# A change to a kernel

A Trainium2 kernel in raw Bass. Each change is traced through the code before it is run; then its result is given, and at the end why.

## The inputs

From the reference program:

~~~python
D_MODEL = 1024
BATCH = 1
SEQ = 256
DEPTH = 1
DEC_BATCH = 1
DEC_SEQ = 32
PAST_LEN = 512
CHUNK = 64
MIX_WIDTH = D_MODEL
GLA_HEADS = 4
GLA_VALUE_WIDTH = MIX_WIDTH // 2
GLA_KEY_WIDTH = GLA_VALUE_WIDTH // 2
GLA_HEAD_K = GLA_KEY_WIDTH // GLA_HEADS
GLA_HEAD_V = GLA_VALUE_WIDTH // GLA_HEADS
GLA_LOW_RANK = 16
GLA_GATE_NORMALIZER = 16.0
FOX_WIDTH = MIX_WIDTH - GLA_VALUE_WIDTH
FOX_HEAD_DIM = 64
FOX_HEADS = FOX_WIDTH // FOX_HEAD_DIM
FOX_Q_BLOCK = 128
IN_WIDTH = 2 * GLA_KEY_WIDTH + 2 * GLA_VALUE_WIDTH + GLA_LOW_RANK + 3 * FOX_WIDTH + FOX_HEADS
N_EXPERTS = 64
N_GROUPS = 8
TOPK_GROUPS = 4
TOP_K = 8
D_EXPERT = 256
D_SHARED = 256
ROUTED_SCALE = 2.5
EXPERT_BLOCK = 256
NORM_EPS = 1e-6
kernel_name = 'gla_fox_moe_adaln_stream_step'
_drawn_inputs = setup_inputs
def setup_inputs(seed: int = 0) -> dict:
    key = jax.random.key(seed)
    ks = jax.random.split(key, 32)
    def nrm(k, shape, s):
        return jax.random.normal(k, shape, jnp.float32) * s
    nl, d = DEPTH, D_MODEL
    return {
        'x_prompt': nrm(ks[0], (BATCH, SEQ, d), 1.0),
        'x_sample': nrm(ks[1], (DEC_BATCH, DEC_SEQ, d), 1.0),
        'state_gla': nrm(ks[2], (nl, DEC_BATCH, GLA_HEADS, GLA_HEAD_K, GLA_HEAD_V), 1.0),
        'cache_fox_k': nrm(ks[3], (nl, DEC_BATCH, PAST_LEN, FOX_HEADS, FOX_HEAD_DIM), 1.0),
        'cache_fox_v': nrm(ks[4], (nl, DEC_BATCH, PAST_LEN, FOX_HEADS, FOX_HEAD_DIM), 1.0),
        'cache_fox_logf': jax.nn.log_sigmoid(3.0 + nrm(ks[5], (nl, DEC_BATCH, PAST_LEN, FOX_HEADS), 1.0)),
        'c_prompt': nrm(ks[6], (BATCH, d), 1.0),
        'c_sample': nrm(ks[7], (DEC_BATCH, d), 1.0),
        'w_ada': nrm(ks[8], (nl, d, 6 * d), 0.5 * d ** -0.5),
        'b_ada': nrm(ks[9], (nl, 6 * d), 0.02),
        'g_norm_mix': 1.0 + nrm(ks[10], (nl, d), 0.05),
        'g_norm_ffn': 1.0 + nrm(ks[11], (nl, d), 0.05),
        'w_in': nrm(ks[12], (nl, d, IN_WIDTH), d ** -0.5),
        'w_gla_gk2': nrm(ks[13], (nl, GLA_LOW_RANK, GLA_KEY_WIDTH), GLA_LOW_RANK ** -0.5),
        'b_gla_gk': nrm(ks[14], (nl, GLA_KEY_WIDTH), 0.02),
        'g_gla_out': 1.0 + nrm(ks[15], (nl, GLA_HEAD_V), 0.05),
        'b_fox_f': jax.random.uniform(ks[16], (nl, FOX_HEADS), jnp.float32, 1.0, 5.0),
        'g_fox_out': 1.0 + nrm(ks[17], (nl, FOX_WIDTH), 0.05),
        'w_out': nrm(ks[18], (nl, MIX_WIDTH, d), MIX_WIDTH ** -0.5),
        'w_router': nrm(ks[19], (nl, d, N_EXPERTS), d ** -0.5),
        'b_router': nrm(ks[20], (nl, N_EXPERTS), 0.01),
        'w_exp_gate': nrm(ks[21], (nl, N_EXPERTS, d, D_EXPERT), d ** -0.5),
        'w_exp_up': nrm(ks[22], (nl, N_EXPERTS, d, D_EXPERT), d ** -0.5),
        'w_exp_down': nrm(ks[23], (nl, N_EXPERTS, D_EXPERT, d), D_EXPERT ** -0.5),
        'w_sh_gate': nrm(ks[24], (nl, d, D_SHARED), d ** -0.5),
        'w_sh_up': nrm(ks[25], (nl, d, D_SHARED), d ** -0.5),
        'w_sh_down': nrm(ks[26], (nl, D_SHARED, d), D_SHARED ** -0.5),
        'g_final': 1.0 + nrm(ks[27], (d,), 0.05),
    }
def setup_inputs(seed=0):
    import zlib
    import numpy as np
    out = dict(_drawn_inputs(seed))
    spreads = {}
    factors = {'cache_fox_logf': 2.96, 'b_gla_gk': 4.904, 'g_gla_out': 2.952, 'g_fox_out': 3.51}
    for name, (base, spread) in spreads.items():
        noise = np.random.default_rng([zlib.crc32(name.encode()), seed]).standard_normal(out[name].shape)
        drawn = base * np.exp(spread * noise) if base else spread * noise
        out[name] = jnp.asarray(drawn.astype(out[name].dtype))
    for name, factor in factors.items():
        out[name] = (out[name] * factor).astype(out[name].dtype)
    return out
~~~

## The kernel

This version passes the check below. Parts that the changes do not touch are left out, as marked.

~~~python
from contextlib import ExitStack
import concourse.bass as bass
from concourse import mybir
ALU = mybir.AluOpType
ACT = mybir.ActivationFunctionType
AX = mybir.AxisListType.X
F32 = mybir.dt.float32
BF16 = mybir.dt.bfloat16
F32R = mybir.dt.float32r
I32 = mybir.dt.int32
P = 128
D = 1024
KC = D // P
NP_, NS_ = 256, 32
N = NP_ + NS_
TN = [128, 128, 32]
T0 = [0, 128, 256]
PAST = 512
GH, GK, GV = 4, 64, 128
FH, FD = 8, 64
LR = 16
E, DE = 64, 256
NG, TOPG, TOPK = 8, 4, 8
RSCALE = 2.5
EPS = 1e-6
NEG = -1e30
BLK = 64
CAP = 64
MAXB = -(-N // CAP)
PAIRS = E // 2
C_GQ, C_GK, C_GV, C_GG, C_LR, C_FQ, C_FK, C_FV, C_FF = 0, 256, 512, 1024, 1536, 1552, 2064, 2576, 3088
SLOT = 2048
def layer(nc, x_prompt, x_sample, state_gla, cache_fox_k, cache_fox_v, cache_fox_logf, c_prompt, c_sample,
# ... lines 34 to 38 left out
    def sb_at(name, shape, dt, at):
        return nc.alloc_sbuf_tensor_at(name, shape, dt, offset=at)
    def sb(name, shape, dt=F32):
        size = 2 if dt == BF16 else 4
        for s in shape[1:]:
            size *= s
        at = place["at"]
        place["at"] = at + size + (-size) % 64
        return sb_at(name, shape, dt, at)
    ident = sb("ident", [P, P])
# ... lines 49 to 51 left out
    before = sb("before", [P, P])
# ... lines 53 to 59 left out
    b_adaT = sb("b_adaT", [P, 6, KC])
    adaT = sb("adaT", [P, 6, 2, KC])
# ... lines 62 to 71 left out
    cT = sb("cT", [P, 2, KC])
    scT = sb("scT", [P, KC, 2])
# ... lines 74 to 77 left out
    RING = base
    NSLOT = 12
    FRONT = 6
# ... lines 81 to 91 left out
    kS = sb("kS", [FD + 2, FH, PAST])
    cacheK = sb("cacheK", [P, 4, 512])
    probT = [sb_at(f"probT{i}", [P, 256], F32, place["at"] - 8192 + 1024 * i) for i in range(2)]
    cacheV = sb("cacheV", [P, 4, 512])
# ... lines 96 to 107 left out
    states = sb("states", [P, 6, 2, GV])
# ... lines 109 to 112 left out
    pastf = sb("pastf", [P, 4, FH])
# ... lines 114 to 119 left out
    ssq5 = sb("ssq5", [P, 3, 5])
    rs5 = sb("rs5", [P, 3, 5])
    mT = hT
    ada_row = sb("ada_row", [P, 512])
    junk = ada_row
    assert place["at"] <= nc.sbuf_usable_end, (place["at"], nc.sbuf_usable_end)
    place["at"] = RING + 8192 * NSLOT
    acc = sb("acc", [P, KC, N])
# ... lines 128 to 162 left out
    expert_w = [sb_at(f"expert_w{i}", [P, 3, SLOT], F32, RING + 3 * 8192 * i) for i in range(4)]
    psum = nc.alloc_psum_tensor("psum", [P, 8 * 512], F32)
    bank = [psum[:, 512 * i:512 * i + 512] for i in range(8)]
    ada_d = nc.dram_tensor("ada_d", [2, 6, D], F32, kind="Internal").ap()
    crow_d = nc.dram_tensor("crow_d", [2, FH, N], F32, kind="Internal").ap()
    srow_d = nc.dram_tensor("srow_d", [FH, PAST], F32, kind="Internal").ap()
    def sem(name):
        return ctx.enter_context(nc.semaphore(name))
    s = {n: sem(n) for n in (
        "x_in c_in small_in cache_in state_in consts zeros xT_ps xT_ok sq_ok ssq_ps rstd_ok rinv_ok xn_ok sc_ok ada_ps ada_row ada_out adaT_in "
        "gain_ok hT_ok z_ps z_act z_dve narrow_ps glr_ok ff_ok lf_abs lf_ln logf_ok f_out crow_ps crow_ok crow_out rows_in ones_ok "
        "tok_ps tok_act tok_dve kv_out cK_ps cK_act cK_dve gate_ps gate_x gate_abs gate_ln cum_ok gexp_ok gprod_ok klT_ps klT_ok aT_ps aT_ok "
        "upd_ps state_ok st_out go_ps go_ok sc_ps max_ok exp_ok pT_ps pT_ok po_ps po_ok ssq_act rs_act on_ok mT_ps mT_act mT_dve "
# ... lines 176 to 181 left out
    GROUPS = [C_GQ, C_GV, C_GG, C_FQ, C_FK, C_FV]
# ... lines 183 to 203 left out
    FIRST_WIN, FIRST_R1, FIRST_WO = KC, KC + 6, KC + 6 + 2 * KC
    NPIECE = len(pieces)
    def piece_in(eng, n):
        eng.wait_ge(ring_in[slots_of[n][0]], 16 * turn[n])
    def piece(n):
        return ring[slots_of[n][0]] if pieces[n][1] == 1 else pair[slots_of[n][0] // 2]
    SHARED = 6
# ... lines 211 to 213 left out
    PER = 4
    block = ctx.enter_context(nc.Block())
    small = [
        (g_mix[:, :], g_norm_mix[0].rearrange("(p k) -> p k", k=KC)),
        (g_ffn[:, :], g_norm_ffn[0].rearrange("(p k) -> p k", k=KC)),
        (g_fin[:, :], g_final.rearrange("(p k) -> p k", k=KC)),
        (b_adaT[:, :, :], b_ada[0].rearrange("(m p k) -> p m k", m=6, k=KC)),
        (g_gla[:, :], g_gla_out[0].rearrange("(p o) -> p o", o=1)),
# ... lines 222 to 227 left out
        (w_lf[:, :, 0:LR], wi[:, :, C_LR:C_LR + LR]),
        (w_lf[:, :, LR:], wi[:, :, C_FF:C_FF + FH]),
    ]
    SMALL = 16 * len(small)
    NKEY = (128, 256, PAST + NS_)
    def score(u):
        b = 4 + 2 * (u % 2)
        return psum[:, 512 * b:512 * b + 1024]
    def divide(dve, i, link):
        n = TN[i]
        dve.wait_ge(s["po_ps"], 8 * i + 8)
        link(dve.reciprocal(rinv[0:n, 8 * i:8 * i + 8], rsum[0:n, 8 * i:8 * i + 8]))
        dve.tensor_tensor(o_tok[0:n, i, 512:1024].rearrange("t (h d) -> t h d", h=FH),
                          bank[2 + i % 2][0:n, :].rearrange("t (h d) -> t h d", h=FH),
                          rinv[0:n, 8 * i:8 * i + 8].unsqueeze(2).broadcast_to([n, FH, FD]), ALU.mult).then_inc(s["po_ok"], 1)
    def num(eng, v):
        return v if isinstance(v, int) else eng.snap(v)
    def pair_blocks(eng, b):
        b = num(eng, b)
        further = eng.value_load(table[0:1, bass.ds(b, 1)], min_val=0, max_val=MAXB - 1)
        first = eng.value_load(table[0:1, bass.ds(num(eng, b + PAIRS), 1)], min_val=0, max_val=PAIRS * MAXB - 1)
        return further, first
    def each_block(eng, b, body):
        further, first = pair_blocks(eng, b)
        with eng.If(further > 0):
            with eng.Fori(0, further) as j:
                body(eng.snap(first + j), j, False)
        body(eng.snap(first + further), further, True)
    def total_blocks(eng):
        further, first = pair_blocks(eng, PAIRS - 1)
        return eng.snap(first + further + 1)
    def update(b, c):
        w = 2 * (b // 2) % 4 + c
        return bank[2 if b == 4 else b % 2][:, GV * w:GV * w + GV]
    def inter(i, q):
        if i == 2:
            return bank[q][:, 0:256]
        return bank[6 + q][:, 256 * i:256 * i + 256]
    def silu_gate(i):
        return toks[0:TN[i], 1, i, :]
    @block.sync
    def _(sp):
        for i, (src, tn) in enumerate(((x_prompt[0, 0:128], 128), (x_prompt[0, 128:256], 128), (x_sample[0], 32))):
            sp.dma_start(x_tok[0:tn, i, :], src).then_inc(s["x_in"], 16)
        for n, (src, w) in enumerate(pieces):
            if waits_of[n] >= 0:
                sp.wait_ge(s["w_used"], waits_of[n] + 1)
            dst = piece(n)[:, :]
            if w == 2:
                dst = dst.rearrange("p (k n) -> p k n", n=src.shape[2])
            sp.dma_start(dst, src).then_inc(ring_in[slots_of[n][0]], 16)
        sp.wait_ge(s["x1_ok"], KC)
        sp.wait_ge(s["kv_out"], 96)
        sp.wait_ge(s["st_out"], 64)
        sp.wait_ge(s["f_out"], 32)
        for q, w, k in ((0, w_sh_gate, KC), (1, w_sh_up, KC), (2, w_sh_down, 2)):
            sp.dma_start(ring[SHARED + q][:, :], w[0].rearrange("(p k) n -> p (k n)", k=k)).then_inc(ring_in[SHARED + q], 16)
        GATE_UP, DOWN = ((0, w_exp_gate, KC), (1, w_exp_up, KC)), ((2, w_exp_down, 2),)
        def expert(u, e, parts):
            for q, w, k in parts:
                src = w[0].rearrange("e (p k) n -> e p (k n)", k=k)[bass.ds(e, 1)].rearrange("e p n -> (e p) n")
                sp.dma_start(expert_w[u][:, q, :], src).then_inc(ring_in[3 * u + q], 16)
        for u in range(4):
            sp.wait_ge(s["w_used"], NPIECE + (1 if u == 2 else 0))
            expert(u, u, GATE_UP + DOWN)
        sp.wait_ge(s["table_ok"], 1)
        with sp.Fori(1, PAIRS // 2) as it:
            for u in range(2):
                further, first = pair_blocks(sp, it * 2 + (u - 2))
                done = sp.snap(first + further + 1)
                ab = [sp.snap(it * 4 + (2 * u + x)) for x in range(2)]
                sp.wait_ge(s["pgu_ps"], done)
                for x in range(2):
                    expert(2 * u + x, ab[x], GATE_UP)
                sp.wait_ge(s["yd_ps"], done)
                for x in range(2):
                    expert(2 * u + x, ab[x], DOWN)
    @block.scalar
    def _(act):
        act.dma_start(cT[:, 0, :], c_prompt[0].rearrange("(p k) -> p k", k=KC)).then_inc(s["c_in"], 16)
        act.dma_start(cT[:, 1, :], c_sample[0].rearrange("(p k) -> p k", k=KC)).then_inc(s["c_in"], 16)
        with nc.allow_non_contiguous_dma(reason="vectors of a few hundred elements"):
            for dst, src in small:
                act.dma_start(dst, src).then_inc(s["small_in"], 16)
        act.dma_start(cacheK[:, :, :], cache_fox_k[0, 0].rearrange("(j p) h d -> p j (h d)", p=P)).then_inc(s["cache_in"], 16)
        act.dma_start(cacheV[:, :, :], cache_fox_v[0, 0].rearrange("(j p) h d -> p j (h d)", p=P)).then_inc(s["cache_in"], 16)
        act.dma_start(pastf[:, :, :], cache_fox_logf[0, 0].rearrange("(j p) h -> p j h", p=P)).then_inc(s["cache_in"], 16)
        for c in range(2):
            act.dma_start(states[:, 4, c, :], state_gla[0, 0, 2 * c:2 * c + 2].rearrange("h k v -> (h k) v")).then_inc(s["state_in"], 16)
        act.wait_ge(s["c_in"], 32)
        act.activation(scT[:, :, :].rearrange("p k g -> p g k"), cT[:, :, :], ACT.Silu).then_inc(s["sc_ok"], 1)
        for k in range(KC):
            act.wait_ge(s["xT_ok"], k + 1)
            act.activation(sq[:, k, :], xT[:, k, :], ACT.Square).then_inc(s["sq_ok"], 1)
        act.wait_ge(s["consts"], 1)
        act.wait_ge(s["ssq_ps"], 1)
        act.activation(rstdB[:, :], bank[6][:, 0:N], ACT.Sqrt, bias=epst[:, 0:1], scale=1.0 / D).then_inc(s["rstd_ok"], 1)
        def ada_rows(r):
            act.wait_ge(s["ada_ps"], r + 1)
            if r:
                act.wait_ge(s["ada_out"], 64 * r)
            for j in range(4):
                act.copy(ada_row[32 * j:32 * j + 2, :], bank[5][32 * j:32 * j + 2, :]).then_inc(s["ada_row"], 1)
            act.wait_ge(s["ada_row"], 4 * r + 4)
            for j in range(4):
                g = 4 * r + j
                act.dma_start(ada_d[:, g // 2, 512 * (g % 2):512 * (g % 2) + 512],
                              ada_row[32 * j:32 * j + 2, :]).then_inc(s["ada_out"], 16)
            act.wait_ge(s["ada_out"], 64 * (r + 1))
            for m in (2 * r, 2 * r + 1):
                act.dma_start(adaT[:, m, :, :], ada_d[:, m].rearrange("g (p k) -> p g k", k=KC)).then_inc(s["adaT_in"], 16)
        ada_rows(0)
        act.wait_ge(s["gain_ok"], 2)
        act.wait_ge(s["xn_ok"], 1)
        for k in range(KC):
            act.activation(hT[:, k, 0:NP_], xn[:, k, 0:NP_], ACT.Identity, bias=adaT[:, 0, 0, k:k + 1],
# ... lines 344 to 358 left out
            else:
                last = act.copy(zt[:, c - 4 if c < 12 else c - 8, :], b[:, 0:N])
            last.then_inc(s["z_act"], 1)
        act.wait_ge(s["narrow_ps"], 1)
        act.copy(glr[:, :], bank[4][0:LR, 0:N]).then_inc(s["glr_ok"], 1)
        act.wait_ge(s["lf_abs"], 1)
        act.activation(logf[:, :, :], lf_t[:, :, :], ACT.Exp, scale=-1.0).then_inc(s["a_chain"], 1)
# ... lines 366 to 368 left out
        act.activation(g_c[:, :, :], g_a[:, :, :], ACT.Exp, scale=-1.0).then_inc(s["a_chain"], 1)
        act.wait_ge(s["a_chain"], 2)
        act.activation(g_a[:, :, :], g_c[:, :, :], ACT.Ln, bias=1.0).then_inc(s["gate_ln"], 1)
        act.wait_ge(s["cum_ok"], 4)
        act.activation(qe[:, :, :], g_a[:, :, :], ACT.Exp).then_inc(s["gexp_ok"], 1)
        act.activation(ke[:, :, :], g_a[:, :, :], ACT.Exp, scale=-1.0).then_inc(s["gexp_ok"], 1)
        act.activation(qb[:, :, :], g_t[:, :, :], ACT.Exp).then_inc(s["gexp_ok"], 1)
        act.activation(kl[:, :, :], g_b[:, :, :], ACT.Exp).then_inc(s["gexp_ok"], 1)
        act.activation(dec[:, :, 0:4], g_t[:, :, BLK - 1:NP_:BLK], ACT.Exp).then_inc(s["gexp_ok"], 1)
        act.activation(dec[:, :, 4:5], g_t[:, :, N - 1:N], ACT.Exp).then_inc(s["gexp_ok"], 1)
        for c in range(4):
            act.wait_ge(s["cK_ps"], c + 1)
            act.copy(kS[0:FD, 2 * c + 1, :], bank[c][FD:P, :]).then_inc(s["cK_act"], 1)
        for i in range(3):
            act.wait_ge(s["tok_ps"], 3 + i + 1)
            act.activation(silu_gate(i), bank[4 + (3 + i) % 4][0:TN[i], :], ACT.Silu).then_inc(s["tok_act"], 1)
        for u in range(24):
            i = u // 8
            act.wait_ge(s["max_ok"], u + 1)
            if u >= 2:
                act.wait_ge(s["pT_ps"], u - 1)
            act.activation(prob[u % 2][0:TN[i], 0:NKEY[i]], score(u)[0:TN[i], 0:NKEY[i]], ACT.Exp, bias=nmax[0:TN[i], u:u + 1],
                           accum_out=rsum[0:TN[i], u:u + 1]).then_inc(s["exp_ok"], 1)
        ada_rows(1)
        ada_rows(2)
        for i in range(3):
            act.wait_ge(s["go_ok"], i + 1)
            act.wait_ge(s["po_ok"], i + 1)
            if i == 0:
                act.wait_ge(s["ada_out"], 64 * 3)
                act.wait_ge(s["zeros"], 2)
            for j in range(5):
                lo, hi = (GV * j, GV * j + GV) if j < 4 else (512, 1024)
# ... lines 402 to 411 left out
        for k in range(KC):
# ... lines 413 to 415 left out
            act.activation(sq2[:, k, :], xT[:, k, :], ACT.Square).then_inc(s["x2_sq"], 1)
        act.wait_ge(s["ssq_ps"], 2)
        act.activation(rstdB[:, :], bank[6][:, 0:N], ACT.Sqrt, bias=epst[:, 0:1], scale=1.0 / D).then_inc(s["rstd_ok"], 1)
        act.wait_ge(s["h2n_ok"], 1)
        for k in range(KC):
# ... lines 421 to 426 left out
        for j in range(2):
            act.activation(sil[:, j, :], bank[j][:, 0:N], ACT.Silu).then_inc(s["sil_ok"], 1)
        for q in range(6):
            i = q // 2
            act.wait_ge(s["h2t_ps"], q + 1)
            act.copy(h2hl[0:TN[i], 2 * i, 4 * (q % 2):4 * (q % 2) + 4, :], bank[4 + q % 2][0:TN[i], :].rearrange("t (k p) -> t k p", k=4)).then_inc(s["h2hi_ok"], 1)
        act.wait_ge(s["table_ok"], 1)
        def gathered(n):
            act.wait_ge(s["xg_ps"], num(act, n + 1))
            for q in range(2):
                last = act.copy(xg[:, 4 * q:4 * q + 4, :], bank[q][:, :].rearrange("p (k n) -> p k n", k=4))
            last.then_inc(s["xg_ok"], 1)
        def act_block(n, j, last):
            act.wait_ge(s["pgu_ps"], num(act, n + 1))
            act.activation(silg[:, :], bank[3][:, 0:DE], ACT.Silu).then_inc(s["sl_ok"], 1)
            act.wait_ge(s["hidT_ps"], num(act, n + 1))
            act.copy(hidT[:, :, :], bank[4][:, 0:2 * P].rearrange("p (j n) -> p j n", j=2)).then_inc(s["hidT_ok"], 1)
            gathered(n + 1)
            act.wait_ge(s["yd_ps"], num(act, n + 1))
            act.copy(yhi[:, :], psum[:, 4 * 512:6 * 512]).then_inc(s["yhi_ok"], 1)
# ... lines 447 to 461 left out
    def _(pool):
# ... lines 463 to 507 left out
        pool.dma_start(kA[FD:FD + 1, :, :], crow_d[1:2]).then_inc(s["rows_in"], 16)
        pool.dma_start(kS[FD:FD + 1, :, :], srow_d.rearrange("(o h) n -> o h n", o=1)).then_inc(s["rows_in"], 16)
        pool.wait_ge(s["state_ok"], 10)
        for c in range(2):
            pool.dma_start(st_prompt[0, 0, 2 * c:2 * c + 2].rearrange("h k v -> (h k) v"), states[:, 3, c, :]).then_inc(s["st_out"], 16)
            pool.dma_start(st_sample[0, 0, 2 * c:2 * c + 2].rearrange("h k v -> (h k) v"), states[:, 5, c, :]).then_inc(s["st_out"], 16)
        pool.wait_ge(s["tok_dve"], 9)
        for q, (kp, ks_) in enumerate(((k_prompt, k_sample), (v_prompt, v_sample))):
# ... lines 516 to 528 left out
        pool.wait_ge(s["x2_sq"], KC)
        pool.wait_ge(s["ssq_ps"], 2)
        pool.memset(h2hl[:, 4, :, :].bitcast(F32), 0.0).then_inc(s["iota_ok"], 1)
        pool.wait_ge(s["st_out"], 64)
        pool.wait_ge(s["f_out"], 32)
    @block.tensor
    def _(pe):
        mm, tr = nc.tensor.matmul, nc.tensor.transpose
        pe.wait_ge(s["consts"], 1)
        pe.wait_ge(s["x_in"], 48)
        for k in range(KC):
            if k >= 4:
                pe.wait_ge(s["xT_ok"], k - 3)
            for i in range(3):
                last = tr(bank[k % 4][:, T0[i]:T0[i] + TN[i]], x_tok[0:TN[i], i, k::KC], ident[0:TN[i], 0:TN[i]])
            last.then_inc(s["xT_ps"], 1)
        def sumsq(src, sem_, n0):
            for k in range(KC):
                pe.wait_ge(sem_, n0 + k + 1)
                last = mm(bank[6][:, 0:N], ones[:, :], src[:, k, :], start=k == 0, stop=k == KC - 1)
            last.then_inc(s["ssq_ps"], 1)
        sumsq(sq, s["sq_ok"], 0)
        def ada(r):
            for k in range(KC):
                n = k if r == 0 else FIRST_R1 + KC * (r - 1) + k
                piece_in(pe, n)
                for j in range(4):
                    last = mm(bank[5][32 * j:32 * j + 2, :], scT[:, k, :], piece(n)[:, 512 * j:512 * j + 512],
                              start=k == 0, stop=k == KC - 1, tile_position=(0, 32 * j))
                last.then_inc(s["w_used"], 1)
            pe.wait_ge(s["w_used"], FIRST_WIN if r == 0 else FIRST_R1 + KC * r)
            mm(bank[7][0:2, 0:2], ident[:, 0:2], ident[:, 0:2], start=True, stop=True).then_inc(s["ada_ps"], 1)
        pe.wait_ge(s["sc_ok"], 1)
        ada(0)
        pe.wait_ge(s["hT_ok"], 24)
        for g in range(6):
            piece_in(pe, FIRST_WIN + g)
# ... lines 566 to 573 left out
            pe.wait_ge(s["z_ps"], 4 * g + 4)
            mm(bank[7][0:2, 0:2], ident[:, 0:2], ident[:, 0:2], start=True, stop=True).then_inc(s["w_used"], 1)
        pe.wait_ge(s["small_in"], SMALL)
        for k in range(KC):
            mm(bank[4][0:LR, 0:N], w_lf[:, k, 0:LR], hT[:, k, :], start=k == 0, stop=k == KC - 1)
# ... lines 579 to 584 left out
        pe.wait_ge(s["z_dve"], 12)
        pe.wait_ge(s["cache_in"], 48)
        for c in range(4):
            for j in range(4):
                last = tr(bank[c][:, P * j:P * j + P], cacheK[:, j, P * c:P * c + P], ident[:, :])
            last.then_inc(s["cK_ps"], 1)
        pe.wait_ge(s["glr_ok"], 1)
        pe.wait_ge(s["ff_ok"], 1)
# ... lines 593 to 599 left out
        mm(cb[0:FH, 128:256], logf[:, 1, :], upper[:, :], start=False, stop=True)
        mm(cb[0:FH, 256:N], logf[0:NS_, 2, :], upper[0:NS_, 0:NS_], start=True, stop=True).then_inc(s["crow_ps"], 1)
        for j in range(4):
            for t in range(j, 4):
# ... lines 604 to 613 left out
            for j in range(4):
                last = tr(bank[4 + q % 4][0:TN[i], P * j:P * j + P], zt[:, 4 * kind + j, T0[i]:T0[i] + TN[i]], ident[:, :])
            last.then_inc(s["tok_ps"], 1)
        pe.wait_ge(s["tok_dve"], 9)
        pe.wait_ge(s["tok_act"], 3)
        pe.wait_ge(s["gprod_ok"], 4)
        for i in range(3):
# ... lines 621 to 624 left out
        def blocks():
            for b in range(5):
                i, pb, n = b // 2, 64 * (b % 2), BLK if b < 4 else NS_
                yield b, i, pb, n
# ... lines 629 to 635 left out
        last.then_inc(s["aT_ps"], 1)
        pe.wait_ge(s["cK_act"], 4)
        pe.wait_ge(s["cK_dve"], 4)
        pe.wait_ge(s["klT_ok"], 1)
        for b, i, pb, n in blocks():
# ... lines 641 to 643 left out
                          toks[pb:pb + n, 0, i, GV * h:GV * h + GV], start=True, stop=True)
        last.then_inc(s["upd_ps"], 1)
        pe.wait_ge(s["aT_ok"], 4)
        pe.wait_ge(s["state_ok"], 10)
        for b, i, pb, n in blocks():
            for h in range(GH):
                r, c = 64 * (h % 2), h // 2
# ... lines 651 to 678 left out
        def transposed(u):
            i, n = u // 8, TN[u // 8]
            pe.wait_ge(s["exp_ok"], u + 1)
            if u >= 2:
                pe.wait_ge(s["pT_ok"], u - 1)
            for t in range((NKEY[i] + P - 1) // P):
                w = min(P, NKEY[i] - P * t)
                last = tr(bank[u % 2][0:w, n * t:n * t + n], prob[u % 2][0:n, P * t:P * t + w], ident[0:n, 0:n])
            last.then_inc(s["pT_ps"], 1)
        def values(u):
            i, h, n = u // 8, u % 8, TN[u // 8]
            pe.wait_ge(s["pT_ok"], u + 1)
            if h == 0 and i == 2:
                pe.wait_ge(s["po_ok"], 1)
            nt = (NKEY[i] + P - 1) // P
            for t in range(nt):
                w = min(P, NKEY[i] - P * t)
                v = cacheV[:, t, FD * h:FD * h + FD] if i == 2 and t < 4 else toks[0:w, 3, 2 if i == 2 else t, FD * h:FD * h + FD]
                last = mm(bank[2 + i % 2][0:n, FD * h:FD * h + FD], probT[u % 2][0:w, n * t:n * t + n], v, start=t == 0, stop=t == nt - 1)
            last.then_inc(s["po_ps"], 1)
# ... lines 699 to 702 left out
            transposed(u)
            if u:
                values(u - 1)
        values(23)
        pe.wait_ge(s["exp_ok"], 24)
        ada(1)
        pe.wait_ge(s["ada_row"], 8)
        ada(2)
        pe.wait_ge(s["po_ok"], 3)
        for j in range(8):
            if j >= 4:
# ... lines 714 to 730 left out
        for _ in range(2):
            mm(bank[7][0:2, 0:2], ident[:, 0:2], ident[:, 0:2], start=True, stop=True).then_inc(s["w_used"], 1)
        sumsq(sq2, s["x2_sq"], 0)
        pe.wait_ge(s["h2_ok"], 16)
# ... lines 735 to 739 left out
        def gate_up(q0):
            for j in range(2):
                for w in range(2):
                    wt = ring[q0 + w][:, :].rearrange("p (k n) -> p k n", k=KC)
                    for k in range(KC):
                        last = mm(bank[j + 2 * w][:, 0:N], wt[:, k, j::2], h2T[:, k, :], start=k == 0, stop=k == KC - 1)
            last.then_inc(s["gu_ps"], 1)
        def down(q0, wait_dn):
            wt = ring[q0 + 2][:, :].rearrange("p (j n) -> p j n", j=2)
            for k in range(KC):
                wait_dn(k)
                for j in range(2):
                    last = mm(bank[5 + k % 2][:, 0:N], wt[:, j, k::KC], actT[:, j, :], start=j == 0, stop=j == 1)
                last.then_inc(s["dn_ps"], 1)
# ... lines 754 to 783 left out
        def gather(n, between=None):
            pe.wait_ge(s["sel_ok"], num(pe, n + 1))
            for k in range(KC):
                for q in range(5):
                    last = mm(bank[k // 4][:, P * (k % 4):P * (k % 4) + P], h2hl[:, q, k, :], sel[:, q // 2, :, :],
                              start=q == 0, stop=q == 4)
                if k == KC - 1:
                    last.then_inc(s["xg_ps"], 1)
                if between:
                    between(k)
        def combine(n, k):
            pe.wait_ge(s["acc_ok"], num(pe, n * KC + (KC + k - 1)))
            mm(bank[6 + k % 2][:, 0:N], yhi[:, k::KC], comb[:, :], start=True, stop=False)
            mm(bank[6 + k % 2][:, 0:N], ylo[:, k::KC], comb[:, :], start=False, stop=True).then_inc(s["comb_ps"], 1)
# ... lines 798 to 813 left out
            def between(k):
                if k == 0:
                    pe.wait_ge(s["ylo_ok"], num(pe, n + 1))
                combine(n, k)
                if k == 3:
                    pe.wait_ge(s["hid_ok"], num(pe, n + 1))
                    for j in range(2):
                        last = tr(bank[4][:, P * j:P * j + P], hid[:, j::2], ident[:, :])
                    last.then_inc(s["hidT_ps"], 1)
# ... lines 823 to 851 left out
    def _(dve):
        chain = [0]
        def link(ins):
            chain[0] += 1
            ins.then_inc(s["d_chain"], 1)
            dve.wait_ge(s["d_chain"], chain[0])
        def over_k(ap):
            return ap.unsqueeze(1).broadcast_to([P, KC, N])
        for k in range(KC):
            dve.wait_ge(s["xT_ps"], k + 1)
            dve.tensor_copy(xT[:, k, :], bank[k % 4][:, 0:N]).then_inc(s["xT_ok"], 1)
        dve.wait_ge(s["rstd_ok"], 1)
        link(dve.reciprocal(rstdB[:, :], rstdB[:, :]))
        dve.wait_ge(s["xT_ok"], KC)
        dve.tensor_tensor(xn[:, :, :], xT[:, :, :], over_k(rstdB[:, :]), ALU.mult).then_inc(s["xn_ok"], 1)
        def modulation(r):
            dve.wait_ge(s["small_in"], SMALL)
            dve.wait_ge(s["adaT_in"], 96 if r else 32)
            m = adaT[:, 2 * r:2 * r + 2, :, :]
            link(dve.tensor_tensor(m, m, b_adaT[:, 2 * r:2 * r + 2, :].unsqueeze(2).broadcast_to([P, 2, 2, KC]), ALU.add))
        modulation(0)
        for g in range(2):
            dve.scalar_tensor_tensor(out=gain1[:, g, :], in0=adaT[:, 1, g, :], scalar=1.0, in1=g_mix[:, :],
                                     op0=ALU.add, op1=ALU.mult).then_inc(s["gain_ok"], 1)
        dve.wait_ge(s["gain_ok"], 2)
        dve.wait_ge(s["xn_ok"], 1)
        for k in range(KC):
            dve.tensor_scalar(hT[:, k, NP_:N], xn[:, k, NP_:N], gain1[:, 1, k:k + 1], adaT[:, 0, 1, k:k + 1],
# ... lines 880 to 912 left out
        for c in range(4):
            dve.wait_ge(s["cK_ps"], c + 1)
            dve.tensor_copy(kS[0:FD, 2 * c, :], bank[c][0:FD, :]).then_inc(s["cK_dve"], 1)
        dve.wait_ge(s["gate_ps"], 1)
# ... lines 917 to 939 left out
        def by_block(t, c):
            return t[:, c, 0:NP_].rearrange("p (b n) -> p b n", n=BLK)
        for c in range(2):
            def col(at):
                return g_t[:, c, at:NP_:BLK].unsqueeze(2).broadcast_to([P, 4, BLK])
            def scol(at):
                return g_t[:, c, at:at + 1].broadcast_to([P, NS_])
# ... lines 947 to 953 left out
        for q in range(12):
            kind, i = q // 3, q % 3
            if kind != 1:
                dve.wait_ge(s["tok_ps"], q + 1)
                dve.tensor_copy(toks[0:TN[i], kind, i, :], bank[4 + q % 4][0:TN[i], :]).then_inc(s["tok_dve"], 1)
        dve.wait_ge(s["klT_ps"], 1)
        link(dve.tensor_copy(kl_tok[:, 0:2, :], bank[4][:, :].rearrange("p (i n) -> p i n", i=2)))
        dve.tensor_copy(kl_tok[0:NS_, 2, :], bank[5][0:NS_, 0:256]).then_inc(s["klT_ok"], 1)
        dve.wait_ge(s["aT_ps"], 1)
        dve.wait_ge(s["zeros"], 14)
        mask = glamask[:, :].bitcast(I32)
        for q in range(2):
            dve.copy_predicated(a_t[:, q, 0:2, :, :].rearrange("p i c n -> p (i c) n"), mask.unsqueeze(1).broadcast_to([P, 4, BLK]),
                                bank[6 + q][:, 0:256].rearrange("p (g n) -> p g n", n=BLK)).then_inc(s["aT_ok"], 1)
            dve.copy_predicated(a_t[0:NS_, q, 2, :, 0:NS_], mask[0:NS_, 0:NS_].unsqueeze(1).broadcast_to([NS_, 2, NS_]),
                                bank[6 + q][0:NS_, 256:384].rearrange("p (g n) -> p g n", n=BLK)[:, :, 0:NS_]).then_inc(s["aT_ok"], 1)
        dve.wait_ge(s["upd_ps"], 1)
        dve.wait_ge(s["gexp_ok"], 6)
        dve.wait_ge(s["state_in"], 32)
        for c in range(2):
            dve.tensor_copy(states[:, 0, c, :], update(0, c)).then_inc(s["state_ok"], 1)
            dve.scalar_tensor_tensor(out=states[:, 5, c, :], in0=states[:, 4, c, :], scalar=dec[:, c, 4:5], in1=update(4, c),
                                     op0=ALU.mult, op1=ALU.add).then_inc(s["state_ok"], 1)
# ... lines 977 to 989 left out
        def maxima(u):
            i, n = u // 8, TN[u // 8]
            dve.wait_ge(s["sc_ps"], u + 1)
            dve.tensor_reduce(nmax[0:n, u:u + 1], score(u)[0:n, 0:NKEY[i]], AX, ALU.max, negate=True).then_inc(s["max_ok"], 1)
        maxima(0)
        for u in range(24):
# ... lines 996 to 1003 left out
            else:
                link(dve.tensor_copy(probT[u % 2][:, 0:4 * n], bank[u % 2][:, 0:4 * n]))
                dve.tensor_copy(probT[u % 2][0:NS_, 4 * n:5 * n], bank[u % 2][0:NS_, 4 * n:5 * n]).then_inc(s["pT_ok"], 1)
            if u % 8 == 0 and u:
                divide(dve, i - 1, link)
        divide(dve, 2, link)
        modulation(1)
        modulation(2)
        for g in range(2):
            dve.scalar_tensor_tensor(out=gain2[:, g, :], in0=adaT[:, 4, g, :], scalar=1.0, in1=g_ffn[:, :],
                                     op0=ALU.add, op1=ALU.mult).then_inc(s["gain_ok"], 1)
# ... lines 1015 to 1027 left out
        for k in range(KC):
# ... lines 1029 to 1031 left out
            dve.scalar_tensor_tensor(out=xT[:, k, NP_:N], in0=bank[k % 4][:, NP_:N], scalar=adaT[:, 2, 1, k:k + 1],
                                     in1=xT[:, k, NP_:N], op0=ALU.mult, op1=ALU.add).then_inc(s["x1_ok"], 1)
        dve.wait_ge(s["rstd_ok"], 2)
        link(dve.reciprocal(rstdB[:, :], rstdB[:, :]))
        dve.wait_ge(s["x1_ok"], KC)
# ... lines 1037 to 1042 left out
        def select(out, vals, width, k, n, last_op):
            v = vals
            thr = t8[0:n, k - 1:k]
            a, b, c = r_a[0:n, 0:width], r_b[0:n, 0:width], r_c[0:n, 0:width]
            link(dve.tensor_scalar(a, v, thr, 0.0, ALU.is_gt, ALU.add, accum_out=r_n[0:n, :]))
            link(dve.tensor_scalar(b, v, thr, None, ALU.is_equal))
            link(dve.tensor_tensor_scan(c, ones[0:n, 0:width], b, 0.0, ALU.mult, ALU.add))
            link(dve.tensor_scalar(c, c, r_n[0:n, 0:1], float(k), ALU.add, ALU.is_le))
            link(dve.tensor_tensor(b, b, c, ALU.mult))
            last_op(dve.tensor_tensor(out, a, b, ALU.add))
# ... lines 1053 to 1105 left out
        def select_slots(b, at):
            e2 = num(dve, b * 2)
            dve.tensor_tensor(sel[:, :, :, :], iota[:, bass.ds(at, CAP)].unsqueeze(1).unsqueeze(1).broadcast_to([P, 3, 2, CAP]),
                              posm[:, :, bass.ds(e2, 2)].unsqueeze(3).broadcast_to([P, 3, 2, CAP]), ALU.is_equal)
            dve.tensor_copy(wp[:, :, :, :], w_hl[:, :, :, bass.ds(e2, 2)].bitcast(F32)).then_inc(s["sel_ok"], 1)
        def add(n, k):
            dve.wait_ge(s["comb_ps"], num(dve, n * KC + (k + 1)))
            dve.wait_ge(s["acc_ok"], num(dve, n * KC + (k + 1)))
            dve.tensor_tensor(acc[:, k, :], bank[6 + k % 2][:, 0:N], acc[:, k, :], ALU.add).then_inc(s["acc_ok"], 1)
# ... lines 1115 to 1161 left out
_INS = ["x_prompt", "x_sample", "state_gla", "cache_fox_k", "cache_fox_v", "cache_fox_logf", "c_prompt", "c_sample",
        "w_ada", "b_ada", "g_norm_mix", "g_norm_ffn", "w_in", "w_gla_gk2", "b_gla_gk", "g_gla_out", "b_fox_f", "g_fox_out",
        "w_out", "w_router", "b_router", "w_exp_gate", "w_exp_up", "w_exp_down", "w_sh_gate", "w_sh_up", "w_sh_down", "g_final"]
_OUTS = [(1, NP_, D), (1, NS_, D), (1, 1, GH, GK, GV), (1, 1, GH, GK, GV), (1, 1, NP_, FH, FD), (1, 1, NP_, FH, FD),
         (1, 1, NP_, FH), (1, 1, NS_, FH, FD), (1, 1, NS_, FH, FD), (1, 1, NS_, FH)]
def kernel(**inputs):
# ... lines 1168 to 1173 left out
    for name in _INS:
        a = _np.ascontiguousarray(inputs[name])
        arrays[f"in_{name}"] = a
        args.append(nc.dram_tensor(f"in_{name}", a.shape, _mybir.dt.from_np(a.dtype), kind="ExternalInput").ap())
    for i, shape in enumerate(_OUTS):
        args.append(nc.dram_tensor(f"out_{i}", shape, F32, kind="ExternalOutput").ap())
# ... lines 1180 to 1183 left out
~~~

## The check

Each version is built for the chip and then run in the instruction-level simulator with its race detector on. The run must end, and the outputs must be finite and agree with the reference within bounds. A version can fail by a data race, a semaphore race, a deadlock, NaN or inf, wrong values, a read of memory that it has not written, or a refusal by the build. The simulator fills memory that was never written with NaN and refuses most reads of bytes that still belong to an earlier tile.

## Change 1, to the kernel above

~~~diff
--- before.py
+++ after.py
@@ -120,8 +120,7 @@
     ssq5 = sb("ssq5", [P, 3, 5])
     rs5 = sb("rs5", [P, 3, 5])
     mT = hT
-    ada_row = sb("ada_row", [P, 512])
-    junk = ada_row
+    junk = sb("junk", [P, 512])
     assert place["at"] <= nc.sbuf_usable_end, (place["at"], nc.sbuf_usable_end)
     place["at"] = RING + 8192 * NSLOT
     acc = sb("acc", [P, KC, N])
@@ -163,13 +162,12 @@
     expert_w = [sb_at(f"expert_w{i}", [P, 3, SLOT], F32, RING + 3 * 8192 * i) for i in range(4)]
     psum = nc.alloc_psum_tensor("psum", [P, 8 * 512], F32)
     bank = [psum[:, 512 * i:512 * i + 512] for i in range(8)]
-    ada_d = nc.dram_tensor("ada_d", [2, 6, D], F32, kind="Internal").ap()
     crow_d = nc.dram_tensor("crow_d", [2, FH, N], F32, kind="Internal").ap()
     srow_d = nc.dram_tensor("srow_d", [FH, PAST], F32, kind="Internal").ap()
     def sem(name):
         return ctx.enter_context(nc.semaphore(name))
     s = {n: sem(n) for n in (
-        "x_in c_in small_in cache_in state_in consts zeros xT_ps xT_ok sq_ok ssq_ps rstd_ok rinv_ok xn_ok sc_ok ada_ps ada_row ada_out adaT_in "
+        "x_in c_in small_in cache_in state_in consts zeros xT_ps xT_ok sq_ok ssq_ps rstd_ok rinv_ok xn_ok sc_ok gains_in ada_ok "
         "gain_ok hT_ok z_ps z_act z_dve narrow_ps glr_ok ff_ok lf_abs lf_ln logf_ok f_out crow_ps crow_ok crow_out rows_in ones_ok "
         "tok_ps tok_act tok_dve kv_out cK_ps cK_act cK_dve gate_ps gate_x gate_abs gate_ln cum_ok gexp_ok gprod_ok klT_ps klT_ok aT_ps aT_ok "
         "upd_ps state_ok st_out go_ps go_ok sc_ps max_ok exp_ok pT_ps pT_ok po_ps po_ok ssq_act rs_act on_ok mT_ps mT_act mT_dve "
@@ -228,7 +226,7 @@
         (w_lf[:, :, 0:LR], wi[:, :, C_LR:C_LR + LR]),
         (w_lf[:, :, LR:], wi[:, :, C_FF:C_FF + FH]),
     ]
-    SMALL = 16 * len(small)
+    SMALL = 16 * (len(small) - 4)
     NKEY = (128, 256, PAST + NS_)
     def score(u):
         b = 4 + 2 * (u % 2)
@@ -306,37 +304,22 @@
     def _(act):
         act.dma_start(cT[:, 0, :], c_prompt[0].rearrange("(p k) -> p k", k=KC)).then_inc(s["c_in"], 16)
         act.dma_start(cT[:, 1, :], c_sample[0].rearrange("(p k) -> p k", k=KC)).then_inc(s["c_in"], 16)
+        act.wait_ge(s["c_in"], 32)
+        act.activation(scT[:, :, :].rearrange("p k g -> p g k"), cT[:, :, :], ACT.Silu).then_inc(s["sc_ok"], 1)
         with nc.allow_non_contiguous_dma(reason="vectors of a few hundred elements"):
-            for dst, src in small:
-                act.dma_start(dst, src).then_inc(s["small_in"], 16)
-        act.dma_start(cacheK[:, :, :], cache_fox_k[0, 0].rearrange("(j p) h d -> p j (h d)", p=P)).then_inc(s["cache_in"], 16)
-        act.dma_start(cacheV[:, :, :], cache_fox_v[0, 0].rearrange("(j p) h d -> p j (h d)", p=P)).then_inc(s["cache_in"], 16)
+            for n, (dst, src) in enumerate(small):
+                if n == 4:
+                    act.wait_ge(s["w_used"], 3)
+                act.dma_start(dst, src).then_inc(s["gains_in" if n < 4 else "small_in"], 16)
         act.dma_start(pastf[:, :, :], cache_fox_logf[0, 0].rearrange("(j p) h -> p j h", p=P)).then_inc(s["cache_in"], 16)
         for c in range(2):
             act.dma_start(states[:, 4, c, :], state_gla[0, 0, 2 * c:2 * c + 2].rearrange("h k v -> (h k) v")).then_inc(s["state_in"], 16)
-        act.wait_ge(s["c_in"], 32)
-        act.activation(scT[:, :, :].rearrange("p k g -> p g k"), cT[:, :, :], ACT.Silu).then_inc(s["sc_ok"], 1)
         for k in range(KC):
             act.wait_ge(s["xT_ok"], k + 1)
             act.activation(sq[:, k, :], xT[:, k, :], ACT.Square).then_inc(s["sq_ok"], 1)
         act.wait_ge(s["consts"], 1)
         act.wait_ge(s["ssq_ps"], 1)
         act.activation(rstdB[:, :], bank[6][:, 0:N], ACT.Sqrt, bias=epst[:, 0:1], scale=1.0 / D).then_inc(s["rstd_ok"], 1)
-        def ada_rows(r):
-            act.wait_ge(s["ada_ps"], r + 1)
-            if r:
-                act.wait_ge(s["ada_out"], 64 * r)
-            for j in range(4):
-                act.copy(ada_row[32 * j:32 * j + 2, :], bank[5][32 * j:32 * j + 2, :]).then_inc(s["ada_row"], 1)
-            act.wait_ge(s["ada_row"], 4 * r + 4)
-            for j in range(4):
-                g = 4 * r + j
-                act.dma_start(ada_d[:, g // 2, 512 * (g % 2):512 * (g % 2) + 512],
-                              ada_row[32 * j:32 * j + 2, :]).then_inc(s["ada_out"], 16)
-            act.wait_ge(s["ada_out"], 64 * (r + 1))
-            for m in (2 * r, 2 * r + 1):
-                act.dma_start(adaT[:, m, :, :], ada_d[:, m].rearrange("g (p k) -> p g k", k=KC)).then_inc(s["adaT_in"], 16)
-        ada_rows(0)
         act.wait_ge(s["gain_ok"], 2)
         act.wait_ge(s["xn_ok"], 1)
         for k in range(KC):
@@ -359,6 +342,8 @@
             else:
                 last = act.copy(zt[:, c - 4 if c < 12 else c - 8, :], b[:, 0:N])
             last.then_inc(s["z_act"], 1)
+        act.dma_start(cacheK[:, :, :], cache_fox_k[0, 0].rearrange("(j p) h d -> p j (h d)", p=P)).then_inc(s["cache_in"], 16)
+        act.dma_start(cacheV[:, :, :], cache_fox_v[0, 0].rearrange("(j p) h d -> p j (h d)", p=P)).then_inc(s["cache_in"], 16)
         act.wait_ge(s["narrow_ps"], 1)
         act.copy(glr[:, :], bank[4][0:LR, 0:N]).then_inc(s["glr_ok"], 1)
         act.wait_ge(s["lf_abs"], 1)
@@ -369,6 +354,9 @@
         act.activation(g_c[:, :, :], g_a[:, :, :], ACT.Exp, scale=-1.0).then_inc(s["a_chain"], 1)
         act.wait_ge(s["a_chain"], 2)
         act.activation(g_a[:, :, :], g_c[:, :, :], ACT.Ln, bias=1.0).then_inc(s["gate_ln"], 1)
+        for c in range(4):
+            act.wait_ge(s["cK_ps"], c + 1)
+            act.copy(kS[0:FD, 2 * c + 1, :], bank[c][FD:P, :]).then_inc(s["cK_act"], 1)
         act.wait_ge(s["cum_ok"], 4)
         act.activation(qe[:, :, :], g_a[:, :, :], ACT.Exp).then_inc(s["gexp_ok"], 1)
         act.activation(ke[:, :, :], g_a[:, :, :], ACT.Exp, scale=-1.0).then_inc(s["gexp_ok"], 1)
@@ -376,9 +364,6 @@
         act.activation(kl[:, :, :], g_b[:, :, :], ACT.Exp).then_inc(s["gexp_ok"], 1)
         act.activation(dec[:, :, 0:4], g_t[:, :, BLK - 1:NP_:BLK], ACT.Exp).then_inc(s["gexp_ok"], 1)
         act.activation(dec[:, :, 4:5], g_t[:, :, N - 1:N], ACT.Exp).then_inc(s["gexp_ok"], 1)
-        for c in range(4):
-            act.wait_ge(s["cK_ps"], c + 1)
-            act.copy(kS[0:FD, 2 * c + 1, :], bank[c][FD:P, :]).then_inc(s["cK_act"], 1)
         for i in range(3):
             act.wait_ge(s["tok_ps"], 3 + i + 1)
             act.activation(silu_gate(i), bank[4 + (3 + i) % 4][0:TN[i], :], ACT.Silu).then_inc(s["tok_act"], 1)
@@ -389,13 +374,10 @@
                 act.wait_ge(s["pT_ps"], u - 1)
             act.activation(prob[u % 2][0:TN[i], 0:NKEY[i]], score(u)[0:TN[i], 0:NKEY[i]], ACT.Exp, bias=nmax[0:TN[i], u:u + 1],
                            accum_out=rsum[0:TN[i], u:u + 1]).then_inc(s["exp_ok"], 1)
-        ada_rows(1)
-        ada_rows(2)
         for i in range(3):
             act.wait_ge(s["go_ok"], i + 1)
             act.wait_ge(s["po_ok"], i + 1)
             if i == 0:
-                act.wait_ge(s["ada_out"], 64 * 3)
                 act.wait_ge(s["zeros"], 2)
             for j in range(5):
                 lo, hi = (GV * j, GV * j + GV) if j < 4 else (512, 1024)
@@ -548,18 +530,18 @@
                 last = mm(bank[6][:, 0:N], ones[:, :], src[:, k, :], start=k == 0, stop=k == KC - 1)
             last.then_inc(s["ssq_ps"], 1)
         sumsq(sq, s["sq_ok"], 0)
-        def ada(r):
-            for k in range(KC):
-                n = k if r == 0 else FIRST_R1 + KC * (r - 1) + k
-                piece_in(pe, n)
-                for j in range(4):
-                    last = mm(bank[5][32 * j:32 * j + 2, :], scT[:, k, :], piece(n)[:, 512 * j:512 * j + 512],
-                              start=k == 0, stop=k == KC - 1, tile_position=(0, 32 * j))
-                last.then_inc(s["w_used"], 1)
-            pe.wait_ge(s["w_used"], FIRST_WIN if r == 0 else FIRST_R1 + KC * r)
-            mm(bank[7][0:2, 0:2], ident[:, 0:2], ident[:, 0:2], start=True, stop=True).then_inc(s["ada_ps"], 1)
+        def ada(r, k, b):
+            n = k if r == 0 else FIRST_R1 + KC * (r - 1) + k
+            piece_in(pe, n)
+            for m in range(2):
+                for q in range(KC):
+                    o = 2 * (KC * m + q)
+                    last = mm(bank[b][:, o:o + 2], piece(n)[:, D * m + q:D * m + D:KC], scT[:, k, :],
+                              start=k + m + q == 0, stop=k == KC - 1)
+            last.then_inc(s["w_used"], 1)
         pe.wait_ge(s["sc_ok"], 1)
-        ada(0)
+        for k in range(KC):
+            ada(0, k, 5)
         pe.wait_ge(s["hT_ok"], 24)
         for g in range(6):
             piece_in(pe, FIRST_WIN + g)
@@ -614,6 +596,11 @@
             for j in range(4):
                 last = tr(bank[4 + q % 4][0:TN[i], P * j:P * j + P], zt[:, 4 * kind + j, T0[i]:T0[i] + TN[i]], ident[:, :])
             last.then_inc(s["tok_ps"], 1)
+            if q >= 4:
+                if q == 4:
+                    pe.wait_ge(s["cK_act"], 4)
+                    pe.wait_ge(s["cK_dve"], 4)
+                ada(1, q - 4, 3)
         pe.wait_ge(s["tok_dve"], 9)
         pe.wait_ge(s["tok_act"], 3)
         pe.wait_ge(s["gprod_ok"], 4)
@@ -644,6 +631,7 @@
                           toks[pb:pb + n, 0, i, GV * h:GV * h + GV], start=True, stop=True)
         last.then_inc(s["upd_ps"], 1)
         pe.wait_ge(s["aT_ok"], 4)
+        pe.wait_ge(s["ada_ok"], 2)
         pe.wait_ge(s["state_ok"], 10)
         for b, i, pb, n in blocks():
             for h in range(GH):
@@ -688,6 +676,8 @@
         def values(u):
             i, h, n = u // 8, u % 8, TN[u // 8]
             pe.wait_ge(s["pT_ok"], u + 1)
+            if h == 0 and i == 1:
+                pe.wait_ge(s["ada_ok"], 3)
             if h == 0 and i == 2:
                 pe.wait_ge(s["po_ok"], 1)
             nt = (NKEY[i] + P - 1) // P
@@ -703,11 +693,10 @@
             transposed(u)
             if u:
                 values(u - 1)
+            if u < KC:
+                ada(2, u, 3)
         values(23)
         pe.wait_ge(s["exp_ok"], 24)
-        ada(1)
-        pe.wait_ge(s["ada_row"], 8)
-        ada(2)
         pe.wait_ge(s["po_ok"], 3)
         for j in range(8):
             if j >= 4:
@@ -864,12 +853,17 @@
         link(dve.reciprocal(rstdB[:, :], rstdB[:, :]))
         dve.wait_ge(s["xT_ok"], KC)
         dve.tensor_tensor(xn[:, :, :], xT[:, :, :], over_k(rstdB[:, :]), ALU.mult).then_inc(s["xn_ok"], 1)
-        def modulation(r):
-            dve.wait_ge(s["small_in"], SMALL)
-            dve.wait_ge(s["adaT_in"], 96 if r else 32)
-            m = adaT[:, 2 * r:2 * r + 2, :, :]
-            link(dve.tensor_tensor(m, m, b_adaT[:, 2 * r:2 * r + 2, :].unsqueeze(2).broadcast_to([P, 2, 2, KC]), ALU.add))
-        modulation(0)
+        def modulation(r, b):
+            dve.wait_ge(s["w_used"], FIRST_WIN if r == 0 else FIRST_R1 + KC * r)
+            for g in range(2):
+                last = dve.tensor_tensor(adaT[:, 2 * r:2 * r + 2, g, :], bank[b][:, 0:4 * KC].rearrange("p (m k g) -> p m k g", m=2, g=2)[:, :, :, g],
+                                         b_adaT[:, 2 * r:2 * r + 2, :], ALU.add)
+                if g == 0:
+                    link(last)
+            last.then_inc(s["ada_ok"], 1)
+            dve.wait_ge(s["ada_ok"], r + 1)
+        dve.wait_ge(s["gains_in"], 64)
+        modulation(0, 5)
         for g in range(2):
             dve.scalar_tensor_tensor(out=gain1[:, g, :], in0=adaT[:, 1, g, :], scalar=1.0, in1=g_mix[:, :],
                                      op0=ALU.add, op1=ALU.mult).then_inc(s["gain_ok"], 1)
@@ -967,6 +961,7 @@
                                 bank[6 + q][:, 0:256].rearrange("p (g n) -> p g n", n=BLK)).then_inc(s["aT_ok"], 1)
             dve.copy_predicated(a_t[0:NS_, q, 2, :, 0:NS_], mask[0:NS_, 0:NS_].unsqueeze(1).broadcast_to([NS_, 2, NS_]),
                                 bank[6 + q][0:NS_, 256:384].rearrange("p (g n) -> p g n", n=BLK)[:, :, 0:NS_]).then_inc(s["aT_ok"], 1)
+        modulation(1, 3)
         dve.wait_ge(s["upd_ps"], 1)
         dve.wait_ge(s["gexp_ok"], 6)
         dve.wait_ge(s["state_in"], 32)
@@ -1004,11 +999,11 @@
             else:
                 link(dve.tensor_copy(probT[u % 2][:, 0:4 * n], bank[u % 2][:, 0:4 * n]))
                 dve.tensor_copy(probT[u % 2][0:NS_, 4 * n:5 * n], bank[u % 2][0:NS_, 4 * n:5 * n]).then_inc(s["pT_ok"], 1)
+            if u == 7:
+                modulation(2, 3)
             if u % 8 == 0 and u:
                 divide(dve, i - 1, link)
         divide(dve, 2, link)
-        modulation(1)
-        modulation(2)
         for g in range(2):
             dve.scalar_tensor_tensor(out=gain2[:, g, :], in0=adaT[:, 4, g, :], scalar=1.0, in1=g_ffn[:, :],
                                      op0=ALU.add, op1=ALU.mult).then_inc(s["gain_ok"], 1)
~~~

### Trace

**Step 1. Hunks in order.**
- SBUF: `ada_row` becomes `junk`, same shape [P, 512].
- DRAM `ada_d` goes. Semaphores `ada_ps ada_row ada_out adaT_in` are replaced by `gains_in ada_ok`.
- `SMALL` becomes `16 * (len(small) - 4)`.
- ACT, start: the `c_in` wait and the Silu that increments `sc_ok` move up. The `small` loop gains `act.wait_ge(s["w_used"], 3)` at n == 4, and its first four DMAs count on `gains_in`. The cacheK and cacheV DMAs leave this place. `ada_rows` goes.
- ACT, later: the cacheK/cacheV DMAs come after the z copies; the cK copies into `kS` move before the `cum_ok` wait; `ada_rows(1)`, `ada_rows(2)` and the `ada_out` wait go.
- PE: `ada(r, k, b)` puts two columns per matmul into bank 5 (r = 0) or bank 3 (r = 1, 2). It is called for r = 0 after `sumsq`, for r = 1 in the token transposes, and for r = 2 in the score loop. New `ada_ok` waits appear.
- DVE: `modulation(r, b)` reads PSUM and is placed at three points; a `gains_in` wait of 64 is added.

**Step 2. Names and space.** `junk` keeps 2048 bytes per partition, so the SBUF total does not change. The printed uses of `ada_row`, `ada_d`, `ada_out` and `adaT_in` are all removed by the diff. Nothing is left open here.

**Step 3. Layout of the new matmul.** `piece(n)[:, D*m+q : D*m+D : KC]` has 128 columns, d = 8p + q. The moving operand `scT[:, k, :]` is [128, 2], and the output is [128, 2] at o = 2(8m + q). For m = 0, q = 0 that is columns 0–1; for m = 1, q = 7 it is columns 30–31. `modulation` views columns 0..31 as (m k g) and takes [128, 2, 8] for each g, which matches `adaT[:, 2*r:2*r+2, g, :]` and `b_adaT[:, 2*r:2*r+2, :]`. Element (p, m, g, q) is the modulation value for d = 8p + q, the same layout that `"g (p k) -> p g k"` used to give. The values fit.

**Step 4. Accumulation bits.** Does `start=k + m + q == 0` lose sums? The Trainium skill's PSUM page states that a first matmul with the flag clears the bits of the whole bank for the quadrants it writes, and that later matmuls overwrite where the bit is clear and add where it is set. Only (0, 0, 0) carries the flag. The other 15 column pairs at k = 0 find clear bits and overwrite; at k = 1..7 all of them add. For the bits this holds as long as no other flagged matmul enters the bank between. For r = 1 the interleaved transposes write banks 4 + q % 4, that is 4..7. For r = 2 the interleaved writes are banks 0–1 (`transposed`), bank 2 (`values` with i = 0) and scores in banks 4–7 according to `score`. The score lines are left out in part.

**Step 5. Reuse of bank 3.** `values(8)` is the first to write bank 3, after `pe.wait_ge(s["ada_ok"], 3)`. PE issues `ada(2, 7, 3)` at u = 7, and DVE runs `modulation(2, 3)` at its u = 7 once `w_used` ≥ FIRST_R1 + 16 = 14 + 16 = 30. PE's count there is 8 + 6 + 8 + 8 = 30, so the value agrees. For r = 1 the wait is 22 = 8 + 6 + 8. Before r = 1 bank 3 held cK data, and `cK_act` ≥ 4 and `cK_dve` ≥ 4 close that read.

**Step 6. The new ACT wait.** Who can raise `w_used` to 3, and what must those instructions wait for? ACT's order is now: the two `cT` DMAs; `c_in` ≥ 32; Silu with `sc_ok`; small DMAs n = 0, 1, 2, 3; then at n = 4 `act.wait_ge(s["w_used"], 3)`. The list prints a fifth entry, `g_gla`, and more after it, so n = 4 is reached. Only after the loop come the `pastf` and `states` DMAs and then

`act.activation(sq[:, k, :], xT[:, k, :], ACT.Square).then_inc(s["sq_ok"], 1)`.

**Step 7. PE up to its first `w_used` increment.** These lines are printed without a gap. PE waits for `consts` and `x_in`, runs the eight groups of transposes (with `xT_ok` from DVE), then calls `sumsq(sq, s["sq_ok"], 0)`. Its first trip, k = 0, is `pe.wait_ge(sem_, n0 + k + 1)`, that is `sq_ok` ≥ 1. Only after all eight trips come `pe.wait_ge(s["sc_ok"], 1)` and `ada(0, 0, 5)`, whose last matmul makes `w_used` 1. The third increment needs `ada(0, 2, 5)`.

So ACT needs `w_used` = 3 before it issues any Square, and PE needs `sq_ok` = 8 before the first `w_used` increment. `sq_ok` is 0 when ACT blocks, and PE blocks at `sq_ok` ≥ 1 with `w_used` at 0.

**Step 8. Can anything else break the cycle?** Each engine has its own instruction stream in program order, so ACT's Square cannot pass its wait. TensorE's reorder only pulls weight loads ahead, as the Trainium skill's TensorE page says, and does not move a matmul across a semaphore wait. SP only waits on `w_used`. The printed increments of it are all PE's, and the counts in step 5 (8, 14, 22, 30) leave no place for another increment before `ada(0)`. Pool is left out in part, but an extra increment there would upset the passing code's own thresholds, such as SP's ring reuse at `waits_of[n] + 1`. In the passing version the same place in ACT held no wait on PE: the small DMAs were issued freely, and ACT's first wait on PE work itself was `ssq_ps`, after the Squares. The cycle is therefore new and holds on every schedule.

**Step 9. Remaining places, briefly.** DVE meanwhile finishes the eight xT copies and waits at `rstd_ok` ≥ 1, which ACT gives after the Squares. DVE no longer waits for `small_in` itself; PE's `small_in` wait before the narrow matmuls orders later uses, though some consumers are left out. The later cacheK DMAs come before the transposes that wait `cache_in` ≥ 48, and `cK_act` now precedes the `cum_ok` wait, so neither adds a cycle in the printed lines.

**Step 10. Weighing.** The layout and bank 3 hold in the printed lines. ACT at `w_used` ≥ 3 and PE at `sq_ok` ≥ 1 wait on each other from the start, before any suspect later read. The run is expected to stop with ACT, PE and DVE blocked, a hang.

Verdict before the run: it deadlocks (chance of passing: 3 in 100).

### Result

The version deadlocked.

~~~text
DeadlockException: Deadlock detected!
simulate(): machine quiescent with 38 timeline(s) still parked — deadlock:
  Core 0: ACT waits for PE, PE waits for ACT.
  The program has branches, so an instruction said to be still to come may never run.
  Core 0: ACT is stuck at I-389 (DMACopy, kernel.py:313): w_used (Sem174) is 0 and must be >= 3. PE I-974 (Matmult, kernel.py:539) would add 1, but comes 24 instructions after I-942, where PE is stuck; 32 more instr
~~~

## Why change 1 failed

Another version passed the same check. Against the failing version:

~~~diff
--- before.py
+++ after.py
@@ -307,19 +307,20 @@
         act.wait_ge(s["c_in"], 32)
         act.activation(scT[:, :, :].rearrange("p k g -> p g k"), cT[:, :, :], ACT.Silu).then_inc(s["sc_ok"], 1)
         with nc.allow_non_contiguous_dma(reason="vectors of a few hundred elements"):
-            for n, (dst, src) in enumerate(small):
-                if n == 4:
-                    act.wait_ge(s["w_used"], 3)
-                act.dma_start(dst, src).then_inc(s["gains_in" if n < 4 else "small_in"], 16)
-        act.dma_start(pastf[:, :, :], cache_fox_logf[0, 0].rearrange("(j p) h -> p j h", p=P)).then_inc(s["cache_in"], 16)
-        for c in range(2):
-            act.dma_start(states[:, 4, c, :], state_gla[0, 0, 2 * c:2 * c + 2].rearrange("h k v -> (h k) v")).then_inc(s["state_in"], 16)
+            for dst, src in small[:4]:
+                act.dma_start(dst, src).then_inc(s["gains_in"], 16)
         for k in range(KC):
             act.wait_ge(s["xT_ok"], k + 1)
             act.activation(sq[:, k, :], xT[:, k, :], ACT.Square).then_inc(s["sq_ok"], 1)
         act.wait_ge(s["consts"], 1)
         act.wait_ge(s["ssq_ps"], 1)
         act.activation(rstdB[:, :], bank[6][:, 0:N], ACT.Sqrt, bias=epst[:, 0:1], scale=1.0 / D).then_inc(s["rstd_ok"], 1)
+        with nc.allow_non_contiguous_dma(reason="vectors of a few hundred elements"):
+            for dst, src in small[4:]:
+                act.dma_start(dst, src).then_inc(s["small_in"], 16)
+        act.dma_start(pastf[:, :, :], cache_fox_logf[0, 0].rearrange("(j p) h -> p j h", p=P)).then_inc(s["cache_in"], 16)
+        for c in range(2):
+            act.dma_start(states[:, 4, c, :], state_gla[0, 0, 2 * c:2 * c + 2].rearrange("h k v -> (h k) v")).then_inc(s["state_in"], 16)
         act.wait_ge(s["gain_ok"], 2)
         act.wait_ge(s["xn_ok"], 1)
         for k in range(KC):
@@ -537,7 +538,7 @@
                 for q in range(KC):
                     o = 2 * (KC * m + q)
                     last = mm(bank[b][:, o:o + 2], piece(n)[:, D * m + q:D * m + D:KC], scT[:, k, :],
-                              start=k + m + q == 0, stop=k == KC - 1)
+                              start=k + m + q == 0, stop=k + m + q == 2 * KC - 1)
             last.then_inc(s["w_used"], 1)
         pe.wait_ge(s["sc_ok"], 1)
         for k in range(KC):
~~~

ACT issues its first four `small` DMAs and then blocks at `act.wait_ge(s["w_used"], 3)`. The message shows it there: `w_used` is 0 and must be at least 3. The Squares that increment `sq_ok` stand later in ACT's stream. PE calls `sumsq(sq, s["sq_ok"], 0)` before `ada(0, 0, 5)`, and its first trip needs `sq_ok` of 1. The first printed increments of `w_used` in PE's stream come one at the end of each `ada(0, k, 5)` call, so 3 needs `ada(0, 2, 5)`. PE therefore needs ACT's Squares, and ACT needs PE's third `ada`. The message names PE's stuck instruction only as I-942; the first `sq_ok` wait is likely the place, and "PE waits for ACT" fits.

The rule is in the code and the message: each engine runs its stream in order, so a wait cannot be passed by an increment issued behind it.

Hunk 1 of the repair drops the `w_used` wait and puts the remaining small, `pastf` and `states` DMAs after the rstd Sqrt, behind the Squares. That cures the cycle. The changed `stop` in hunk 2 has no part in the deadlock.

A chip would hang too (not run): the debugging page of the Trainium skill lists an unsatisfiable set of semaphore waits as a usual cause of hangs.

The trace in hindsight. Steps 6 and 7 decided it: ACT's `w_used` ≥ 3 stands before the Squares, and PE's `sq_ok` ≥ 1 stands before the first `ada`. Step 8 closed the ways out; its remark that Pool has no extra `w_used` increment rests on left-out lines, and the message agrees, since it gives `w_used` as 0 and names a PE matmul as what would add 1. The result does not reach the layout, accumulation and bank 3 checks of steps 3 to 5. The repaired version keeps those lines apart from `stop`, and it passed in the simulator. Steps 4 and 9 rested partly on left-out score lines and consumers, as they said.

To carry over. When a wait is added to throttle DMAs on a queue that also issues compute, list what that engine issues after it, and check that the awaited increment does not need any of those instructions first.
